# A change to a kernel

A Trainium2 kernel in raw Bass. Each change is traced through the code before it is run; then its result is given, and at the end why.

## The inputs

From the reference program:

~~~python
D_MODEL = 1024
BATCH = 1
SEQ = 256
DEPTH = 1
GRID_W = 64
CTX_LEN = 256
HEAD_DIM = 64
GLA_WIDTH = D_MODEL // 4
RWKV_WIDTH = D_MODEL // 4
SSD_WIDTH = D_MODEL - GLA_WIDTH - RWKV_WIDTH
GLA_HEADS = GLA_WIDTH // HEAD_DIM
GLA_DV = HEAD_DIM
GLA_DK = HEAD_DIM // 2
GLA_KEY_WIDTH = GLA_HEADS * GLA_DK
GLA_GATE_RANK = 16
GLA_GATE_TAU = 16.0
GLA_CHUNK = 16
RWKV_HEADS = RWKV_WIDTH // HEAD_DIM
RWKV_N = HEAD_DIM
RWKV_DECAY_RANK = 32
RWKV_A_RANK = 32
RWKV_GATE_RANK = 64
RWKV_DECAY_SCALE = 0.606531
RWKV_LN_EPS = 64e-5
SSD_HEADS = SSD_WIDTH // HEAD_DIM
SSD_P = HEAD_DIM
SSD_N = 128
SSD_GROUPS = 2
SSD_CONV = 4
SSD_CHUNK = 64
N_EXPERTS = 32
TOP_K = 4
D_FF = D_MODEL
SWIGLU_LIMIT = 7.0
SWIGLU_ALPHA = 1.702
NORM_EPS = 1e-6
GLA_COLS = 2 * GLA_KEY_WIDTH + 2 * GLA_WIDTH + 2 * GLA_GATE_RANK
RWKV_COLS = 3 * RWKV_WIDTH + 2 * RWKV_DECAY_RANK + RWKV_A_RANK + RWKV_GATE_RANK
SSD_XBC = SSD_WIDTH + 2 * SSD_GROUPS * SSD_N
IN_COLS = GLA_COLS + RWKV_COLS + SSD_COLS
~~~

The reference program's inputs, by name, type and shape:

~~~text
x: float32 [1, 256, 1024]
c: float32 [1, 1024]
ctx: float32 [1, 256, 1024]
c_ctx: float32 [1024]
w_ada: float32 [1, 1024, 6144]
b_ada: float32 [1, 6144]
norm1_g: float32 [1, 1024]
norm2_g: float32 [1, 1024]
w_in: float32 [1, 1024, 3280]
gla_gate_w: float32 [1, 2, 16, 128]
gla_gate_b: float32 [1, 2, 128]
gla_norm_g: float32 [1, 4, 64]
rw_mu: float32 [1, 2, 928]
rw_w0: float32 [1, 2, 256]
rw_w2: float32 [1, 2, 32, 256]
rw_a0: float32 [1, 256]
rw_a2: float32 [1, 32, 256]
rw_g2: float32 [1, 64, 256]
rw_kk: float32 [1, 256]
rw_ka: float32 [1, 256]
rw_rk: float32 [1, 4, 64]
rw_lnx_g: float32 [1, 4, 64]
rw_lnx_b: float32 [1, 4, 64]
ssd_conv_w: float32 [1, 4, 1024]
ssd_conv_b: float32 [1, 1024]
ssd_dt_bias: float32 [1, 2, 8]
ssd_a_log: float32 [1, 2, 8]
ssd_d: float32 [1, 8]
ssd_norm_g: float32 [1, 512]
w_out: float32 [1, 1024, 1024]
router_w: float32 [1, 1024, 32]
router_b: float32 [1, 32]
moe_w_gu: float32 [1, 32, 1024, 2048]
moe_b_gu: float32 [1, 32, 2048]
moe_w_down: float32 [1, 32, 1024, 1024]
moe_b_down: float32 [1, 32, 1024]
final_norm_g: float32 [1024]
~~~

## The kernel

This version passes the check below. Parts that the changes do not touch are left out, as marked.

~~~python
from contextlib import ExitStack
import concourse.bass as bass
import numpy as np
from concourse import mybir
from concourse.alu_op_type import AluOpType as ALU
F32 = mybir.dt.float32
I32 = mybir.dt.int32
ACT = mybir.ActivationFunctionType
P = 128
D, L, NT = 1024, 256, 512
KD = D // P
GRID_W = 64
DECAY = 0.606531
E, TOPK, FF, SLOTS = 32, 4, 1024, 64
LOWEST = -3.0e38
EXTRA = L * TOPK // SLOTS
# ... lines 17 to 24 left out
(C_ID, C_TI, C_ONE, C_TIB, C_TX, C_TXB, C_BTI, C_BTX, C_BTIB, C_BTXB, C_HEAD) = range(11)
# ... lines 26 to 30 left out
C_N = C_SMALL + 3
(S_LT, S_GT, S_LE, S_GE, S_ID) = range(5)
def constants():
# ... lines 34 to 45 left out
    last[:, 65] = (np.arange(P) // E + 1) * SLOTS
# ... lines 47 to 57 left out
        self.full, self.free, self.at = full, free, {}
# ... lines 59 to 66 left out
    def claim(self, pe, name):
        g, _, before, _ = self.at[name]
        if before > 0:
            pe.wait_ge(self.free[g], before)
    def filled(self, name, ins):
        ins.then_inc(self.full[self.at[name][0]], 1)
    def arrived(self, eng, name):
        g, value, _, _ = self.at[name]
        eng.wait_ge(self.full[g], value)
    def drained(self, name, ins):
        ins.then_inc(self.free[self.at[name][0]], 1)
    def partly(self, eng, name, parts):
        g, _, before, _ = self.at[name]
        eng.wait_ge(self.free[g], before + parts)
    def emptied(self, eng, name):
        g, _, _, after = self.at[name]
        eng.wait_ge(self.free[g], after)
def tile(c, lat=False, n=128):
    return ((c, n),), lat
PROJ = {
    "ll": ((((RW0 + 768, 96), (768, 32)), False),),
    "gq": (tile(0, True), tile(128)),
    "gv": (tile(256), tile(384)),
    "og": (tile(512, True), tile(640, True)),
    "B": (tile(SSD0 + 1024), tile(SSD0 + 1152)),
    "C": (tile(SSD0 + 1280, True), tile(SSD0 + 1408, True)),
    "xs0": (tile(SSD0 + 512), tile(SSD0 + 640)),
    "xs1": (tile(SSD0 + 768), tile(SSD0 + 896)),
    "z0": (tile(SSD0, True), tile(SSD0 + 128, True)),
    "z1": (tile(SSD0 + 256, True), tile(SSD0 + 384, True)),
    "rk": (tile(RW0 + 256), tile(RW0 + 384)),
    "rr": (tile(RW0, True), tile(RW0 + 128, True)),
    "sg": (tile(RW0 + 864, True, 64),),
    "rv": (tile(RW0 + 512), tile(RW0 + 640)),
}
W_GROUPS = [("ll", "gq"), ("gv", "og"), ("B", "C"), ("xs0", "xs1"), ("z0", "z1"), ("rk", "rr"), ("sg", "rv")]
def ranges_of(g):
    return [r for name in W_GROUPS[g] for ranges, _ in PROJ[name] for r in ranges]
def width_of(g):
    return sum(n for _, n in ranges_of(g))
def spots():
    at = {}
    for g, names in enumerate(W_GROUPS):
        col = 0
        for name in names:
            for j, (ranges, lat) in enumerate(PROJ[name]):
                m = sum(n for _, n in ranges)
                at[name, j] = (g, col, m, L if lat else NT)
                col += m
    return at
SPOTS = spots()
ADA_AFTER = {("ll", 0): 1, ("gq", 1): 2, ("gv", 0): 1, ("gv", 1): 1, ("og", 0): 1, ("og", 1): 1, ("B", 1): 1, ("z0", 0): 1,
             ("xs0", 1): 2, ("xs1", 0): 1, ("xs1", 1): 1, ("z0", 1): 1, ("z1", 0): 1, ("z1", 1): 1}
BUSY_ADA = 5
DOUBLINGS = 6
TILE_ORDER = ((0, 1, 2, 3), (1, 0, 3, 2))
def round_table():
    t = [("ada0", 4, 1), ("mt0", 4, 1)]
    t += [(f"h{i}", i % 2, 2) for i in range(4)]
    t += [("dtp", 2, 1), ("dt", 3, 1)]
    t += [("ll", 0, 2), ("gq", 1, 1), ("gz", 2, 1), ("gv", 0, 1), ("gk", 2, 1), ("gs", 3, 1), ("og", 1, 1), ("gvt", 2, 1), ("gc", 3, 1)]
    t += [("B", 0, 1), ("C", 1, 1), ("ada1", 4, 1), ("mt1", 4, 1), ("xs0", 0, 1), ("xs1", 1, 1), ("gS", 3, 1), ("z0", 0, 1), ("z1", 1, 1)]
    t += [(f"l{i}", 2, 1) for i in range(9)]
    t += [("Bt", 3, 1), ("sc", 0, 1), ("rk", 1, 1), ("cc", 3, 1), ("ada2", 4, 1), ("mt2", 4, 1), ("go", 3, 1), ("xst0", 2, 1), ("rr", 0, 1),
          ("gn", 3, 1), ("xst1", 2, 1), ("sg", 1, 1)]
    t += [("st", 1, 1), ("rv", 0, 1), ("rz0", 1, 1), ("rz1", 1, 1), ("ra", 1, 1), ("rkn", 0, 1), ("rg", 1, 1), ("rvt", 0, 1)]
    for q in range(4):
        t += [(f"dc{q}", 2, 4), (f"yp{q}", 3, 1)]
# ... lines 135 to 141 stand in the diff
    def both(name, bank, parts=1):
        t.extend((f"{name}{d}", bank(d), parts) for d in (0, 1))
    doubling = lambda d: 2 * d
    lower, upper = (lambda d: 4 + 2 * d), (lambda d: 5 + 2 * d)
    def prepare(s, part):
        if part == 0:
            both(f"cu{s}", upper)
        if part == 1:
            both(f"ab{s}", lower)
        if part == 2:
            both(f"ak{s}", lower)
        if part == 3:
            both(f"bk{s}", lower)
            both(f"at{s}", upper)
        if part == 4:
            both(f"bv{s}", lower)
    def conclude(s, part):
        if part == 0:
            both(f"qg{s}", lower)
        if part == 1:
            both(f"mt{s}", lower)
        if part == 2:
            both(f"nv{s}", lower)
        if part == 3 and s > 0:
            both(f"rs{2 * s}", lower)
        if part == 4 and s < 3:
            both(f"rs{2 * s + 1}", lower)
        if part == 5 and s >= 2:
            both(f"ol{s}", lower)
    for part in range(4):
        prepare(0, part)
    for s in range(4):
        for j in range(DOUBLINGS):
            both(f"D{j}{s}", doubling, 2)
        if s < 3:
            prepare(s + 1, 0)
        prepare(s, 4)
        if s:
            for part in range(5):
                conclude(s - 1, part)
        if s < 3:
            prepare(s + 1, 1)
            prepare(s + 1, 2)
            prepare(s + 1, 3)
        else:
            conclude(2, 5)
    for part in (0, 1, 2, 3, 5):
        conclude(3, part)
    t.append(("ro", 0, 1))
    return t
def hybrid_block(nc, a):
    with ExitStack() as ctx:
        sem = lambda name: ctx.enter_context(nc.semaphore(name))
        arena = ctx.enter_context(nc.sbuf_tensor("arena", [P, WORDS], F32))
        ints = ctx.enter_context(nc.sbuf_tensor("ints", [P, 2 * EXTRA + 8], I32))
        PS = ctx.enter_context(nc.psum_tensor("PS", [P, 8, 512], F32))
# ... lines 198 to 213 left out
        C = keep.take(C_N, P)
# ... lines 215 to 279 left out
        PLAIN, TURNED, SERIES = 0, 1, 2
# ... lines 281 to 314 left out
        h2k, hg = ma.take(2, D), ma.take(2, KD, 2 * SLOTS)
        bgrow = ma.take(FF)
        bdn, m5r, fgr = bgrow, hg[:, 1].rearrange("p k t -> p (k t)"), hg[:, 0].rearrange("p k t -> p (k t)")
        this_e = ma.take(SLOTS)
        gates, spos = ma.take(2, E), ma.take(2, E)
# ... lines 320 to 325 left out
        after = lambda first, n: Area(first.offset, first.offset + n)
# ... lines 327 to 329 left out
        act_, selw = biases.take(512), biases.take(2, 2, SLOTS)
        factors = after(W2A, 1024)
        ye, actT = factors.take(512), factors.take(4, 2, SLOTS)
        rows = after(csil, 768)
        SW, sel = rows.take(2, L), rows.take(2, 2 * SLOTS)
        gT = after(rtw, 256).take(L)
        small_masks = after(C[:, C_SMALL, :], 256)
        rt1, rt2 = small_masks.take(2, E), small_masks.take(2, E)
        left = small_masks.take(2, E + 4)
        BD = slice(64, 64 + E)
        r2 = sgm[:, 0:L]
        partial = glu[:, 0:L]
        msk3 = act_[:, 0:192].rearrange("p (a b) -> p a b", a=2)
# ... lines 343 to 348 left out
        R = Rounds(round_table(), full, free)
# ... lines 350 to 355 left out
        late_in = sem("late_in")
# ... lines 357 to 374 left out
        rt_max, rt_exp, mask_ready, gates_ready, onehot_ready = named("rt_max rt_exp mask_ready gates_ready onehot_ready")
        sel_ready, selw_ready, gathered, hg_ready, glu_ready, sig_ready, act_ready = named(
            "sel_ready selw_ready gathered hg_ready glu_ready sig_ready act_ready")
        ye_ready, selT_done, sw_ready, scattered, bias_gated = named("ye_ready selT_done sw_ready scattered bias_gated")
        actT_done, actT_ready, te_ready, extra_pos = named("actT_done actT_ready te_ready extra_pos")
        f_sq, f_var, fg_ready, out_ready, out_done = named("f_sq f_var fg_ready out_ready out_done")
        def pair(name, n=1024):
            g = R.group(name)
            if g == 4:
                return PS[:, 7, 0:min(n, 512)]
            return PS[:, 2 * g:2 * g + 2, :].rearrange("p a b -> p (a b)")[:, 0:n]
        def bank_of(name):
            return PS[:, 2 * R.group(name) + 1, :]
        def o_of(h):
            return h % 2 * 2 + h // 2
        def bank(name, n=512):
# ... lines 391 to 398 left out
        def small_mask(i, *shape):
            m = C[:, C_SMALL:C_SMALL + 3, :].rearrange("p a b -> p (a b)")[:, 64 * i:64 * i + 64]
# ... lines 401 to 413 left out
        def Cb(i, n=1):
            return C[:, i:i + n, :].rearrange("p a b -> p (a b)")
# ... lines 416 to 432 left out
        place, before = {}, {}
# ... lines 434 to 456 left out
        def _(sp):
# ... lines 458 to 460 left out
            def load_ada(n):
                s = place["ada", n][0]
                slot_wait("ada", n)
                if n < 8:
                    first = arena[:, slots[s].offset:slots[s].offset + 4096]
                    sp.dma_start(first, a["ada_first"][n // 2].rearrange("p k c -> p (k c)")).then_inc(slot_full[s], 16)
# ... lines 467 to 492 left out
            for x in range(2):
                sp.dma_start(bgrow[32 * x:32 * x + E, :], a["moe_b_gu"][0, :, FF * x:FF * x + FF]).then_inc(late_in, 16)
            sp.dma_start(bdn[BD, 0:D], a["moe_b_down"][0]).then_inc(late_in, 16)
# ... lines 496 to 498 left out
            for q in range(PER * GROUP):
# ... lines 500 to 510 left out
                elif r == 7:
                    R.arrived(sp, "hk0")
                    R.arrived(sp, "hk1")
# ... lines 514 to 520 left out
            R.emptied(sp, "lst")
# ... lines 522 to 606 left out
        def _(act):
            steps = [0]
            def step(ins):
                ins.then_inc(act_step, 1)
                steps[0] += 1
# ... lines 612 to 639 left out
            conv = {"B": (BT, 4, NT), "C": (CT, 6, L), "xs0": (xsT[:, 0:2, :], 0, NT), "xs1": (xsT[:, 2:4, :], 2, NT)}
# ... lines 641 to 693 left out
            conv_start("C")
            level_exp(3)
            conv_end("B")
            conv_end("C")
# ... lines 698 to 810 left out
            act.activation(small[:, 44:45], Cb(C_ONE)[:, 0:1], ACT.Ln)
            R.emptied(act, "rv2")
            inverse_root(bon_tmp, bon_tmp).then_inc(root_ready, 1)
            act.activation(small[:, 44:45], Cb(C_ONE)[:, 0:1], ACT.Ln)
# ... lines 815 to 818 left out
            R.drained("m5", act.copy(m5r[BD, :], pair("m5")[BD, :]))
# ... lines 820 to 830 left out
            R.arrived(act, "hk0")
            R.drained("hk0", act.copy(by_parity(h2k[:, 0, :]), in_pairs(pair("hk0"))))
            R.arrived(act, "hk1")
            R.drained("hk1", act.copy(by_parity(h2k[:, 1, :]), in_pairs(pair("hk1"))))
            act.activation(small[:, 44:45], Cb(C_ONE)[:, 0:1], ACT.Sigmoid)
            def copy_gathered(half, count, buffer, bank):
                act.wait_ge(gathered, count)
                act.copy(hg[:, buffer, 4 * half:4 * half + 4, :].rearrange("p k t -> p (k t)"), PS[:, bank, :]).then_inc(hg_ready, 1)
# ... lines 839 to 856 left out
            def extra_expert(j):
                n = j + E
                act.wait_ge(gathered, j + (E + 1))
                act.copy(hg[:, 1, 0:4, :].rearrange("p k t -> p (k t)"), PS[:, 2, :]).then_inc(hg_ready, 1)
# ... lines 861 to 874 left out
            R.emptied(act, "lst")
# ... lines 876 to 901 left out
        def _(dve):
            steps = [0]
            def step(ins):
                ins.then_inc(vec_step, 1)
                steps[0] += 1
# ... lines 907 to 971 left out
            conv = {"B": (BT, 4, NT), "C": (CT, 6, L), "xs0": (xsT[:, 0:2, :], 0, NT), "xs1": (xsT[:, 2:4, :], 2, NT)}
# ... lines 973 to 1028 left out
            convolve(1, "C")
# ... lines 1030 to 1302 left out
                for j in range(4):
                    k = 4 * i + j
                    ins = dve.scalar_tensor_tensor(out=xT[:, k, :], in0=pair(f"w{i}")[:, L * j:L * j + L], scalar=mod[:, 16 + k, 0:1],
                                                   in1=xT[:, k, :], op0=ALU.mult, op1=ALU.add)
                    if j < 3:
                        step(ins)
                R.drained(f"w{i}", ins)
                settle()
                R.emptied(dve, f"w{i}")
                half = flat(xT[:, 4 * i:4 * i + 4, :])
                dve.tensor_tensor(sq2[:, 4 * L * i:4 * L * i + 4 * L], half, half, ALU.mult).then_inc(squares_ready, 1)
            R.arrived(dve, "n2")
            R.drained("n2", dve.tensor_scalar(r2, pair("n2", L), 1.0 / D, EPS, ALU.mult, ALU.add))
            dve.wait_ge(root_ready, 3)
            for k in range(KD):
                dve.scalar_tensor_tensor(out=h2T[:, k, :], in0=xT[:, k, :], scalar=A2[:, k:k + 1], in1=r2,
                                         op0=ALU.mult, op1=ALU.mult).then_inc(h2_scaled, 1)
            step(dve.memset(wide[:, :, E:], LOWEST))
            R.arrived(dve, "rt")
            R.drained("rt", dve.tensor_copy(partial, pair("rt", L)))
            R.arrived(dve, "rs")
            R.drained("rs", dve.tensor_tensor(lgt, pair("rs", 64).rearrange("p (a b) -> p a b", a=2), rbb.unsqueeze(1).to_broadcast([P, 2, E]), ALU.add))
            R.emptied(dve, "rs")
            for i in range(2):
                step(dve.max(top8[:, i, :], lgt[:, i, :]))
            settle()
            step(dve.memset(top8[:, :, TOPK:8], LOWEST))
            bce = lambda c: c.to_broadcast([P, 2, E])
            dve.tensor_tensor(rt1, lgt, bce(top8[:, :, 0:1]), ALU.subtract).then_inc(rt_max, 1)
            settle()
            for i in range(2):
                step(dve.match_replace(out=left[:, i, :], in_to_replace=top8[:, i, :], in_values=wide[:, i, :], imm_value=-LOWEST))
            settle()
            dve.tensor_tensor(rt2, left[:, :, 0:E], lgt, ALU.not_equal).then_inc(mask_ready, 1)
            dve.wait_ge(mask_ready, 1)
            dve.tensor_copy(msk3.rearrange("p a (r e) -> p a r e", r=3), rt2.unsqueeze(2).to_broadcast([P, 2, 3, E])).then_inc(mask_ready, 1)
            dve.wait_ge(rt_exp, 1)
            run(dve.tensor_tensor(gates, rt1, rt2, ALU.mult))
            run(dve.tensor_reduce(small[:, 34:36], gates, mybir.AxisListType.X, ALU.add))
            run(dve.reciprocal(small[:, 34:36], small[:, 34:36]))
            dve.tensor_tensor(gates, gates, bce(small[:, 34:36].unsqueeze(2)), ALU.mult).then_inc(gates_ready, 1)
            R.arrived(dve, "pos")
            R.drained("pos", dve.scalar_tensor_tensor(out=spos, in0=pair("pos", 64).rearrange("p (a b) -> p a b", a=2), scalar=1.0, in1=rt2, op0=ALU.add, op1=ALU.mult))
            R.emptied(dve, "pos")
            run(dve.tensor_scalar(spos, spos, -1.0, None, ALU.add))
            slot_ids = C[:, C_IOTA, :][:, 0:SLOTS]
            def select_pair(first):
                for i in range(2):
                    for b in range(2):
# ... lines 1352 to 1363 stand in the diff
                                            ALU.is_equal, ALU.mult)
                    ins.then_inc(selw_ready, 1)
                dve.tensor_copy(this_e[0:2 * E, :], lastc[0:2 * E, bass.ds(e + 96, 1)].to_broadcast([2 * E, SLOTS])).then_inc(te_ready, 1)
            def pos_of(e):
                return lambda i: spos[:, i, bass.ds(e, 1)]
            def activate(n, up_done):
                up_done()
                for half in range(2):
                    cols = slice(256 * half, 256 * half + 256)
                    at = n * 4 + 2 * half
                    by_rest = lambda ap: ap[:, cols].rearrange("p (k q) -> p q k", k=2)
                    of_half = lambda x: PS[:, x, :].rearrange("p (q k) -> p q k", k=4)[:, :, 2 * half:2 * half + 2]
                    dve.tensor_scalar(by_rest(glu), of_half(0), LIMIT, None, ALU.min).then_inc(glu_ready, 1)
                    dve.tensor_scalar(by_rest(lin), of_half(1), LIMIT, -LIMIT, ALU.min, ALU.max).then_inc(moe_vec, 1)
                    dve.wait_ge(glu_ready, n * 2 + (half + 1))
                    dve.wait_ge(moe_vec, at + 1)
                    dve.scalar_tensor_tensor(out=lin[:, cols], in0=lin[:, cols], scalar=1.0, in1=glu[:, cols], op0=ALU.add, op1=ALU.mult).then_inc(moe_vec, 1)
                    dve.wait_ge(moe_vec, at + 2)
                    dve.wait_ge(sig_ready, n * 2 + (half + 1))
                    dve.tensor_tensor(act_[:, cols], lin[:, cols], sgm[:, cols], ALU.mult).then_inc(act_ready, 1)
            def expert(m, i, weighs, selects, closing=None):
                n = m * GROUP + i
                def up_done():
                    r, used = ring_at(m, i, 3)
                    dve.wait_ge(ring_free[r], used + 1)
                activate(n, up_done)
                if weighs:
                    dve.wait_ge(selT_done, n + 1)
                    weigh_tokens(n + 1, pos_of(n + 1))
                if selects:
                    dve.wait_ge(gathered, n + 3)
                    select_pair(n + 3)
                if closing:
                    closing()
                r, used = ring_at(m, i, 5)
                dve.wait_ge(ring_free[r], used + 1)
                dve.tensor_tensor(ye, PS[:, 3, :], m5h, ALU.mult).then_inc(ye_ready, 1)
            def extra_expert(j, e):
                dve.wait_ge(selT_done, j + E)
                for i in range(2):
                    dve.tensor_scalar(xpos[:, i:i + 1], spos[:, i, bass.ds(e, 1)], ibase[:, bass.ds(j + E, 1)], None, ALU.subtract).then_inc(extra_pos, 1)
                dve.wait_ge(extra_pos, j * 2 + 2)
                for i in range(2):
                    dve.tensor_scalar(sel[:, i, 0:SLOTS], slot_ids, xpos[:, i:i + 1], None, ALU.is_equal).then_inc(sel_ready, 1)
                weigh_tokens(e, lambda i: xpos[:, i:i + 1])
                def up_done():
                    r, used = extra_at(j, 3)
                    dve.wait_ge(ring_free[r], used + 1)
                activate(j + E, up_done)
# ... lines 1413 to 1416 left out
            dve.wait_ge(late_in, 48)
            R.emptied(dve, "m5")
            dve.tensor_tensor(bdn[BD, :], bdn[BD, :], m5r[BD, :], ALU.mult).then_inc(bias_gated, 1)
            dve.wait_ge(gathered, 2)
            select_pair(2)
            def overflow_places():
                R.arrived(dve, "idx")
                R.drained("idx", dve.tensor_copy(cd[:, 1:2], pair("idx", 1)[0:96, :]))
                R.emptied(dve, "idx")
                dve.tensor_scalar(onehot[0:96, :], lastc[0:96, 0:EXTRA], cd[:, 1:2], cd[:, 0:1], ALU.is_equal, ALU.mult).then_inc(onehot_ready, 1)
            def overflow_list():
                R.arrived(dve, "lst")
                step(dve.tensor_copy(ints[:, 0:1], pair("lst", 1)))
                step(dve.tensor_copy(ints[:, 8:8 + EXTRA], pair("lst", 64)[:, 16:16 + EXTRA]))
                dve.wait_ge(zeroed, 2)
                R.drained("lst", dve.tensor_copy(ibase[:, E:E + EXTRA], pair("lst", 64)[:, 32:32 + EXTRA]))
# ... lines 1433 to 1441 left out
            R.emptied(dve, "lst")
# ... lines 1443 to 1456 left out
        def _(pe):
            owed = []
            def mm(out, lhsT, rhs, start=True, stop=True, skip=False):
                ins = pe.matmul(out, lhsT, rhs, start=start, stop=stop, skip_group_check=skip)
                return ins
# ... lines 1462 to 1465 left out
            def stay_busy(name, n):
                for _ in range(n):
                    pe.matmul(pair(name)[:, 0:P], ident, ident, start=True, stop=True)
            ident = Cb(C_ID)
            pe.wait_ge(ident_in, 16)
            pe.wait_ge(silu_c, 1)
            def modulation(n):
# ... lines 1473 to 1477 left out
                for j in range(4):
                    at = slots[s].offset + 512 * j + (2048 * (n % 2) if n < 8 else 0)
                    ins = mm(pair(f"ada{i}")[32 * j:32 * j + 32, 0:512], csil[:, n % 8, :], arena[:, at:at + 512],
                             start=n % 8 == 0, stop=n % 8 == 7, skip=True)
# ... lines 1482 to 1489 left out
            def modulation_columns(i):
                R.emptied(pe, f"ada{i}")
                R.claim(pe, f"mt{i}")
                for c in range(4):
                    ins = pe.transpose(pair(f"mt{i}")[:, c * P:c * P + P], modrow[:, c * P:c * P + P], ident)
# ... lines 1495 to 1519 left out
            for k in range(KD):
                j = k % 4
                w = dtw_and_next[:, 16 * k:16 * k + 32]
                ins = mm(pair("dtp")[32 * j:32 * j + 32, 0:512], w, hT[:, k, :], start=k < 4, stop=k >= 4, skip=True)
# ... lines 1524 to 1527 left out
            for t in range(4):
                ins = mm(pair("dt")[:, 16 * t:16 * t + 16], dt_quarters[:, t * P:t * P + P], C[:, C_IOTA, 80:96])
# ... lines 1530 to 1573 left out
            def values_by_token(name):
                R.claim(pe, name)
                src = gvT if name == "gvt" else vT
                for t in range(4):
                    for c in range(2):
                        ins = pe.transpose(pair(name)[:, 256 * t + c * P:256 * t + c * P + P], src[:, c, t * P:t * P + P], ident)
                R.filled(name, ins)
            def inputs_by_token(i):
                R.claim(pe, f"xst{i}")
                for t in range(2):
                    for c in range(4):
                        ins = pe.transpose(pair(f"xst{i}")[:, 512 * t + c * P:512 * t + c * P + P],
                                           xsT[:, c, (2 * i + t) * P:(2 * i + t + 1) * P], ident)
# ... lines 1587 to 1598 left out
            for t in range(2):
                ins = pe.transpose(pair("gk")[:, t * P:t * P + P], gkc[:, t * P:t * P + P], ident)
# ... lines 1601 to 1604 left out
            for t, d, terms in ((0, 0, ((C_TXB, 0), (C_ONE, 1))), (0, 1, ((C_TX, 0),)), (1, 0, ((C_TXB, 1),)), (1, 1, ((C_TX, 1), (C_ONE, 0)))):
# ... lines 1606 to 1613 left out
            for d, (u1, u2, m1, m2, lo) in enumerate(((2, 3, C_TI, C_TI, P), (3, 2, C_ONE, C_TIB, 0))):
# ... lines 1615 to 1622 left out
            project_in("C", 0)
            project_in("C", 1)
# ... lines 1625 to 1659 left out
            for t in range(2):
                for g in range(2):
                    ins = pe.transpose(pair("Bt")[:, 256 * t + g * P:256 * t + g * P + P], BT[:, g, t * P:t * P + P], ident)
# ... lines 1663 to 1676 left out
            sums = [(0, F, ((C_TXB, 0), (C_ONE, 1))), (0, Bw, ((C_TX, 0),)), (1, F, ((C_TXB, 1),)), (1, Bw, ((C_TX, 1), (C_ONE, 0))),
                    (2, F, ((C_TI, 2),)), (2, Bw, ((C_TIB, 2), (C_ONE, 3))), (3, F, ((C_TI, 3), (C_ONE, 2))), (3, Bw, ((C_TIB, 3),))]
# ... lines 1679 to 1688 left out
            for q in range(2):
                for p in range(2):
                    h = 2 * q + p
                    for t in range(2):
                        mm(pair("go")[64 * p:64 * p + 64, 256 * q:256 * q + 256], gvk[:, 2 + t, 64 * h:64 * h + 64], att[:, h, t, :],
                           start=t == 0, stop=False, skip=True)
                for d in range(2):
                    ins = mm(pair("go")[:, 256 * q:256 * q + 256], gSt[:, d, P * q:P * q + P], qI[:, d, :], start=False, stop=d == 1, skip=True)
# ... lines 1697 to 1706 left out
            def running_sums(q):
                name = f"dc{q}"
                R.claim(pe, name)
                for hh in range(2):
                    h = 2 * q + hh
                    out = pair(name)[:, 512 * hh:512 * hh + 512]
                    for d, (u1, u2, m1, m2, lo) in enumerate(((2, 3, C_TI, C_TI, P), (3, 2, C_ONE, C_TIB, 0))):
# ... lines 1714 to 1717 left out
            def head_pair(q):
                R.claim(pe, f"yp{q}")
                for hh in range(2):
# ... lines 1721 to 1725 left out
                    mm(out[:, 0:256], x2_, w[:, 0:256], stop=False, skip=True)
                    mm(out[:, 128:256], x3_, w[:, 256:384], start=False, stop=False, skip=True)
                    mm(out[:, 0:128], x2_, w[:, 384:512], start=False, stop=False, skip=True)
                    mm(out[:, 0:256], x3_, w[:, 512:768], start=False, stop=False, skip=True)
                    mm(out[:, 0:256], Sst[:, 0, 64 * h:64 * h + 64], ci[:, 0:256], start=False, stop=False, skip=True)
                    ins = mm(out[:, 0:256], Sst[:, 1, 64 * h:64 * h + 64], ci[:, 256:512], start=False, skip=True)
# ... lines 1732 to 1817 left out
            def tokens(s):
                for d in range(2):
# ... lines 1820 to 1822 left out
                    for x, src in enumerate((beh[d], kah[d])):
                        for c in range(2):
                            ins = pe.transpose(bank(name)[:, 256 * x + c * P:256 * x + c * P + P], src[:, c, :], ident)
                    Q.filled(name, ins)
                for d in range(2):
# ... lines 1828 to 1830 left out
                    for c in range(2):
                        ins = pe.transpose(bank(name)[:, c * P:c * P + P], AR[d][:, s % 2, c, :, 0, :], ident)
# ... lines 1833 to 1843 left out
            def double(s, j, d):
# ... lines 1845 to 1854 left out
                for r, u in tiles:
                    mm(out(r, u)[:, :, SERIES, :], ident[halves(r), halves(r)], XT[d][halves(r), s % 2, u, :, SERIES, :], stop=False, skip=True)
                for m in range(2):
                    if j < DOUBLINGS - 1:
                        for r, u in tiles:
                            x = XT[d][halves(r), s % 2, u, m]
                            mm(out(r, u)[:, m, PLAIN, :], x[:, TURNED, :], x[:, PLAIN, :], start=False, stop=False, skip=True)
                    first = TURNED if j < DOUBLINGS - 2 else SERIES
                    for r, u in tiles:
                        x = XT[d][halves(r), s % 2, u, m]
                        ins = mm(out(r, u)[:, m, first:SERIES + 1, :], x[:, PLAIN, :], x[:, first:SERIES + 1, :], start=False, stop=m == 1, skip=True)
# ... lines 1866 to 1892 left out
            def updates(s):
                for d in range(2):
# ... lines 1895 to 1897 left out
                    for c in range(2):
                        for x in range(2):
                            for p in range(2):
                                for q in range(2):
                                    h = 2 * c + p
                                    mv = QG[d][halves(q), o_of(h), 0, :] if x else Vt[halves(q), tt, 64 * h:64 * h + 64]
                                    ins = mm(out[halves(p), q, 64 * c:64 * c + 64], bt_of(s, d, 1 - x, q, h), mv, start=x == 0, stop=x == 1, skip=True)
# ... lines 1905 to 1915 left out
            def outputs(s):
                for d in range(2):
# ... lines 1918 to 1920 left out
                    for c in range(2):
# ... lines 1922 to 1925 left out
                        for x in range(2):
                            for p in range(2):
                                for q in range(2):
                                    h = 2 * c + p
                                    st = QG[d][halves(q), o_of(h), 0, :] if x else Vt[halves(q), tt, 64 * h:64 * h + 64]
                                    ins = mm(out[halves(p), q, P + 64 * c:P + 64 * c + 64], st, (mb if x else mk)[d][halves(q), s - 2, o_of(h), :],
                                             start=x == 0, stop=x == 1, skip=True)
# ... lines 1933 to 1939 left out
            for g in range(2):
                for t in range(2):
                    ins = mm(pair("sn")[:, 256 * g:256 * g + 256], Cb(C_ONE), ssq[:, 2 * g + t, :], start=t == 0, stop=t == 1)
# ... lines 1943 to 1987 left out
            for tt in (2, 3):
                for q in range(2):
                    for c in range(2):
                        at = L * c + P * (tt - 2) + 64 * q
                        for d in range(2):
                            s = TILE_ORDER[d].index(tt)
                            i = 2 * s + (q if d == 0 else 1 - q)
                            for p in range(2):
                                ins = mm(bank("ro")[halves(p), at:at + 64], state(d, i)[halves(p), c, :], rhop[d][halves(p), s - 2, q, c, :],
                                         start=d == 0, stop=d == 1, skip=True)
            Q.filled("ro", ins)
            def project(i, tiles_k):
                for k in tiles_k:
                    s, nth = place["out", k // 2]
                    if i == 0 and k % 2 == 0:
                        pe.wait_ge(slot_full[s], 16 * nth)
                    w = slots[s].rearrange("p (k c) -> p k c", k=2)[:, k % 2, :]
                    for j in range(4):
                        m = 4 * i + j
                        ins = mm(pair(f"w{i}")[:, L * j:L * j + L], w[:, m * P:m * P + P], cat[:, k, :],
                                 start=k == 4 and j % 2 == 0, stop=k == 3, skip=True)
                return ins
            R.claim(pe, "w0")
            project(0, (4, 5, 6))
            Q.emptied(pe, "ro")
            R.claim(pe, "rm")
            R.filled("rm", mm(pair("rm", 512), Cb(C_HEAD), oT.rearrange("p a b -> p (a b)")))
            project(0, (7,))
            pe.wait_ge(squares_ready, 1)
            R.claim(pe, "rv2")
            R.filled("rv2", mm(pair("rv2", 512), Cb(C_HEAD), osq))
            project(0, (0, 1))
            R.claim(pe, "w1")
            project(1, (4, 5, 6, 7, 0, 1))
            pe.wait_ge(cat_ready, 1)
            R.filled("w0", project(0, (2, 3)))
            R.filled("w1", project(1, (2, 3)))
            owed.extend(slot_free[2 + n] for n in range(4))
            def spread_columns(dst, columns):
                for k in range(KD):
                    ins = mm(dst[:, k * P:k * P + P], columns(k).to_broadcast([P, P]), ident)
                    if k < KD - 1:
                        pay(ins)
                return ins
            def block_squares(i):
                pe.wait_ge(squares_ready, 2 + i)
                for k in range(4 * i, 4 * i + 4):
                    ins = mm(pair("n2", L), Cb(C_ONE), sq2[:, L * k:L * k + L], start=k == 0, stop=k == 7)
                return ins
            R.claim(pe, "n2")
            block_squares(0)
            R.claim(pe, "m5")
            R.filled("m5", spread_columns(pair("m5"), lambda k: mod[:, 40 + k, 0:1]))
            R.filled("n2", block_squares(1))
            def residual(t):
                R.claim(pe, f"xk{t}")
                for k in range(KD):
                    ins = mm(pair(f"xk{t}")[:, k * P:k * P + P], xT[:, k, t * P:t * P + P], ident, start=k % 4 == 0, stop=False, skip=True)
                R.filled(f"xk{t}", ins)
            def by_token(t):
                R.claim(pe, f"hk{t}")
                for k in range(KD):
# ... lines 2050 to 2055 stand in the diff
                j = k % 4
                ins = mm(pair("rt")[32 * j:32 * j + 32, 0:L], rtw[:, k, :], h2T[:, k, :], start=k < 4, stop=k >= 4, skip=True)
            R.filled("rt", ins)
            R.emptied(pe, "rt")
            R.claim(pe, "rs")
# ... lines 2061 to 2080 stand in the diff
                for t in ts:
                    for half in range(2):
                        rows = slice(64 * half, 64 * half + 64)
                        ins = mm(PS[:, 4 + 2 * t + half, :], SW[rows, buffer, t * P:t * P + P], ye[rows, :], start=False, stop=last, skip=True)
                return ins
            def weighted_bias(t):
                pe.wait_ge(bias_gated, 1)
                for half in range(2):
                    mm(PS[:, 4 + 2 * t + half, :], gT[BD, t * P:t * P + P], bdn[BD, 512 * half:512 * half + 512], start=False, stop=False, skip=True)
            def keep_warm(n):
                for _ in range(n):
                    mm(PS[:, 2, 0:P], ident, ident)
            def gather(half, bank):
                for k in range(4):
# ... lines 2095 to 2105 stand in the diff
                            ins = mm(PS[64 * half:64 * half + 64, x, :], hidden(k),
                                     w[:, 1024 * x + 512 * half:1024 * x + 512 * half + 512], start=k == 0, stop=k == 7, skip=True)
                    if k % 2 == 1:
                        ins.then_inc(ring_free[r], 1)
                    if k == 0:
                        between()
                    if k == 3:
                        pe.wait_ge(te_ready, n + 1)
                        for x in range(2):
                            for half in range(2):
                                mm(PS[64 * half:64 * half + 64, x, :], this_e[32 * x:32 * x + E, :],
                                   bgrow[32 * x:32 * x + E, 512 * half:512 * half + 512], start=False, stop=False, skip=True)
            def select_back(n):
                pe.wait_ge(selw_ready, n * 2 + 2)
                for t in range(2):
                    ins = pe.transpose(PS[:, 3, t * P:t * P + P], selw[:, t, :, :].rearrange("p a b -> p (a b)"), ident)
                ins.then_inc(selT_done, 1)
            def turn(n, half, dst):
                pe.wait_ge(act_ready, n * 2 + (half + 1))
                if half == 0:
                    pe.wait_ge(sw_ready, n + 2)
                for c in range(2):
                    ins = pe.transpose(dst[:, c * P:c * P + P], act_[:, (2 * half + c) * P:(2 * half + c + 1) * P], ident)
                ins.then_inc(actT_done, 1)
            def down(n, at, between=None):
                for h in range(2):
                    r, used = at(4 + h)
                    pe.wait_ge(ring_full[r], used * 16 + 16)
                    w = ring[r].rearrange("p (k c) -> p k c", k=4)
                    for k in range(4):
                        if h == 0 and k % 2 == 0:
                            pe.wait_ge(actT_ready, n * 2 + (k // 2 + 1))
                        for half in range(2):
                            ins = mm(PS[64 * half:64 * half + 64, 3, :], actT[:, k, h, :], w[:, k, 512 * half:512 * half + 512],
                                     start=h == 0 and k == 0, stop=h == 1 and k == 3, skip=True)
                    ins.then_inc(ring_free[r], 1)
                    if h == 0 and between:
                        between()
            def expert(m, i, gathers, opening=None, closing=None):
                n = m * GROUP + i
                at = lambda s: ring_at(m, i, s)
                first = isinstance(m, int) and n == 0
                def scatter_before():
                    if not first:
                        pe.wait_ge(ye_ready, n + 1)
                        pe.wait_ge(sw_ready, n + 1)
# ... lines 2152 to 2159 stand in the diff
                    scatter((i + 1) % 2, (1,))
                turn(n, 0, PS[:, 3, 0:256])
                if closing:
                    closing()
                if gathers:
                    if i % 2 == 0:
                        pe.wait_ge(sel_ready, n * 2 + 8)
                    pe.wait_ge(hg_ready, n + 2)
                    gather(i % 2, 2)
                turn(n, 1, PS[:, 0, 0:256])
                down(n, at, final_gains if isinstance(m, int) and n == E - 1 else None)
            def final_gains():
                spread_columns(PS[:, 0:2, :].rearrange("p a b -> p (a b)"), lambda k: pc[:, 80 + k:81 + k]).then_inc(fg_ready, 1)
            def extra_expert(j):
                n = j + E
                at = lambda s: extra_at(j, s)
                pe.wait_ge(ye_ready, n + 1)
                pe.wait_ge(sw_ready, n + 1)
                scatter(1, (0, 1))
                select_back(n)
                pe.wait_ge(sel_ready, j * 2 + (2 * E + 2))
                for k in range(KD):
                    for t in range(2):
                        ins = mm(PS[:, 2, SLOTS * k:SLOTS * k + SLOTS], h2k[:, t, k * P:k * P + P], sel[:, t, 0:SLOTS], start=t == 0, stop=t == 1)
                ins.then_inc(gathered, 1)
                pe.wait_ge(hg_ready, j + (E + 1))
                packed = hg[:, 1, 0:4, :].rearrange("p k t -> p (k t)")
                up(n, at, lambda k: packed[:, SLOTS * k:SLOTS * k + SLOTS], lambda: None)
# ... lines 2188 to 2203 stand in the diff
                keep_warm(12)
                pe.wait_ge(onehot_ready, 1)
# ... lines 2206 to 2216 stand in the diff
            expert(0, 2, True)
            expert(0, 3, True)
            with pe.Fori(1, LAST) as m:
                for i in range(GROUP):
                    expert(m, i, True)
            for i in range(GROUP):
                expert(LAST, i, i < 2, None, (None, None, overflow_places, overflow_list)[i])
            R.emptied(pe, "lst")
            extra = pe.value_load(ints[0:1, 0:1], min_val=0, max_val=EXTRA)
            with pe.If(extra > 0):
                pe.wait_ge(fg_ready, 2)
                with pe.Fori(0, extra) as j:
                    extra_expert(j)
            pe.wait_ge(ye_ready, extra + (E + 1))
            pe.wait_ge(sw_ready, extra + (E + 1))
            for t in range(2):
                scatter(1, (t,), last=True).then_inc(scattered, 1)
_KEPT = ["moe_w_gu", "moe_b_gu", "moe_w_down", "moe_b_down"]
def lay_out(inputs):
    one = {name: np.asarray(value)[0] for name, value in inputs.items() if name not in ("c", "c_ctx", "final_norm_g")}
    rows = lambda v: np.asarray(v).reshape(-1, P)
    def padded(v):
        r = np.zeros((1, P), np.float32)
        r[0, :v.shape[0]] = v
        return r
    columns = [rows(one["b_ada"]), rows(inputs["c"]), rows(inputs["c_ctx"]), rows(one["norm1_g"]), rows(one["norm2_g"]),
               rows(inputs["final_norm_g"])]
    for mu in one["rw_mu"]:
        columns += [rows(mu[0:768]), padded(mu[768:864]), padded(mu[864:928])]
    columns += [rows(one[n]) for n in ("rw_a0", "rw_kk", "rw_ka", "rw_rk", "rw_lnx_g", "rw_lnx_b", "ssd_conv_w", "ssd_conv_b",
                                       "ssd_norm_g", "gla_norm_g")]
    spread = lambda v: np.broadcast_to(np.asarray(v).reshape(1, -1), (P, np.asarray(v).size))
    params = np.concatenate([np.concatenate(columns, 0).T, spread(one["ssd_d"])], 1)
    by_rows = lambda w: w.reshape(KD, P, -1).transpose(1, 0, 2)
    w2a, gw, g2 = np.zeros((P, 512), np.float32), np.zeros((P, 256), np.float32), np.zeros((P, 256), np.float32)
    for d in range(2):
        w2a[32 * d:32 * d + 32, 256 * d:256 * d + 256] = one["rw_w2"][d]
        gw[96 + 16 * d:112 + 16 * d, P * d:P * d + P] = one["gla_gate_w"][d]
    w2a[64:96, 0:256] = one["rw_a2"]
    g2[0:64] = one["rw_g2"]
    w_in, w_ada = one["w_in"], one["w_ada"]
    flat = lambda w: by_rows(w).reshape(P, -1)
    mats = np.concatenate([spread(one["rw_w0"]), spread(one["gla_gate_b"]), spread(one["ssd_dt_bias"]), spread(one["ssd_a_log"]),
                           spread(one["router_b"]), w2a, gw, g2, flat(w_in[:, DT0:DT0 + 16]), flat(one["router_w"])], 1)
    tokens = np.concatenate([one["ctx"], one["x"]], 0).reshape(4, P, D).transpose(1, 0, 2)
    xT = one["x"].T.reshape(KD, P, L).transpose(1, 0, 2)
    ada = by_rows(w_ada)
    laid = dict(consts=constants(), params=params, mats=mats, tokens=tokens, xT=xT,
                ada_first=np.stack([ada[:, 2 * m:2 * m + 2, 0:2048] for m in range(4)]),
# ... lines 2266 to 2284 left out
~~~

## The check

Each version is built for the chip and then run in the instruction-level simulator with its race detector on. The run must end, and the outputs must be finite and agree with the reference within bounds. A version can fail by a data race, a semaphore race, a deadlock, NaN or inf, wrong values, a read of memory that it has not written, or a refusal by the build. The simulator fills memory that was never written with NaN and refuses most reads of bytes that still belong to an earlier tile. The race detector takes semaphore waits and drains, with what follows from them, as order. Queue order serves between TensorE's matmuls and transposes, except in the row-tile case below; on another engine it does not order a compute instruction's write after an earlier compute instruction's read, whatever the distance. It also counts as data races, when nothing orders them, two engines on one PSUM bank and 32-partition quadrant, reads included; two matmuls from different row tiles of one tiling mode into one bank and quadrant; and two Pool instructions in which different Q7 cores both read or both write the same 16 partitions, the cores being counted from each operand's start partition. A wait on an engine's compute instruction covers its earlier compute instructions. Most reads of SBUF or PSUM bytes last written under another tensor's name are refused, padding included.

## Change 1, to the kernel above

~~~diff
--- before.py
+++ after.py
@@ -135,7 +135,7 @@
     t += [("sn", 3, 1), ("rb", 1, 1)]
     t += [("rm", 1, 1), ("rv2", 2, 1)]
     t += [("w0", 3, 1), ("w1", 0, 1), ("m5", 1, 1), ("n2", 3, 1), ("xk0", 2, 0), ("xk1", 3, 0), ("rt", 0, 1), ("rs", 1, 1),
-          ("hk0", 0, 1), ("hk1", 1, 1), ("pos", 0, 1), ("gt", 0, 1), ("cnd", 0, 1), ("idx", 1, 1), ("lst", 1, 1)]
+          ("hk0", 0, 1), ("pos", 1, 1), ("hk1", 0, 1), ("gt", 0, 1), ("idx", 1, 1), ("lst", 1, 1)]
     return t
 def rwkv_round_table():
     t = []
@@ -1352,12 +1352,11 @@
                         ins = dve.tensor_scalar(sel[:, i, SLOTS * b:SLOTS * b + SLOTS], slot_ids, spos[:, i, bass.ds(first + b, 1)], None, ALU.is_equal)
                         ins.then_inc(sel_ready, 1)
             select_pair(0)
-            R.arrived(dve, "gt")
-            R.drained("gt", dve.tensor_copy(gT[BD, :], bank_of("gt")[BD, 0:L]))
             cd = cand[0:96, :]
             lastc = C[:, C_IOTA, :]
-            R.arrived(dve, "cnd")
-            R.drained("cnd", dve.tensor_scalar(cd[:, 0:1], pair("cnd", 1)[0:96, :], lastc[0:96, 66:67], None, ALU.is_gt))
+            R.arrived(dve, "gt")
+            step(dve.tensor_scalar(cd[:, 0:1], pair("gt", 1)[0:96, :], lastc[0:96, 66:67], None, ALU.is_gt))
+            R.drained("gt", dve.tensor_copy(gT[BD, :], bank_of("gt")[BD, 0:L]))
             def weigh_tokens(e, pos):
                 for i in range(2):
                     ins = dve.tensor_scalar(selw[:, i, :, :], slot_ids.unsqueeze(1).to_broadcast([P, 2, SLOTS]), pos(i), gates[:, i, bass.ds(e, 1)],
@@ -2050,6 +2049,7 @@
                     ins = pe.transpose(pair(f"hk{t}")[:, k * P:k * P + P], h2T[:, k, t * P:t * P + P], ident)
                 R.filled(f"hk{t}", ins)
             residual(0)
+            residual(1)
             R.claim(pe, "rt")
             for k in range(KD):
                 pe.wait_ge(h2_ready, k + 1)
@@ -2061,20 +2061,13 @@
             for t in range(2):
                 ins = mm(pair("rs")[:, E * t:E * t + E], partial[:, t * P:t * P + P], C[:, C_IOTA, 96:128])
             R.filled("rs", ins)
-            residual(1)
             by_token(0)
-            by_token(1)
             R.claim(pe, "pos")
             pe.wait_ge(mask_ready, 1)
             mm(pair("pos")[:, 0:E], Cb(C_TX), rt2[:, 0, :])
             mm(pair("pos")[:, E:2 * E], Cb(C_ONE), rt2[:, 0, :], stop=False)
             R.filled("pos", mm(pair("pos")[:, E:2 * E], Cb(C_TX), rt2[:, 1, :], start=False))
-            R.claim(pe, "gt")
-            pe.wait_ge(late_in, 48)
-            pe.wait_ge(gates_ready, 1)
-            for t in range(2):
-                ins = mm(bank_of("gt")[BD, t * P:t * P + P], gates[:, t, :], ident, skip=True)
-            R.filled("gt", ins)
+            by_token(1)
             for name in ("m5", "n2", "hk0", "hk1"):
                 R.emptied(pe, name)
             def scatter(buffer, ts, last=False):
@@ -2095,11 +2088,13 @@
                     for t in range(2):
                         ins = mm(PS[:, bank, P * k:P * k + P], h2k[:, t, (4 * half + k) * P:(4 * half + k) * P + P], sel[:, t, :], start=t == 0, stop=t == 1)
                 ins.then_inc(gathered, 1)
-            def up(n, at, hidden, between):
+            def up(n, at, hidden, between, by_halves=False):
                 for k in range(KD):
                     r, used = at(k // 2)
                     if k % 2 == 0:
                         pe.wait_ge(ring_full[r], used * 16 + 16)
+                    if by_halves and k == 4:
+                        pe.wait_ge(hg_ready, n + 2)
                     w = ring[r][:, 2048 * (k % 2):2048 * (k % 2) + 2048]
                     for x in range(2):
                         for half in range(2):
@@ -2152,8 +2147,8 @@
                         scatter((i + 1) % 2, (0,))
                     select_back(n)
                 if i % 2 == 0:
-                    pe.wait_ge(hg_ready, n + 2)
-                up(n, at, lambda k: hg[:, i // 2, k, SLOTS * (i % 2):SLOTS * (i % 2) + SLOTS], scatter_before)
+                    pe.wait_ge(hg_ready, n + (1 if first else 2))
+                up(n, at, lambda k: hg[:, i // 2, k, SLOTS * (i % 2):SLOTS * (i % 2) + SLOTS], scatter_before, first)
                 if opening:
                     opening()
                 if not first:
@@ -2188,16 +2183,19 @@
                 turn(n, 0, PS[:, 3, 0:256])
                 turn(n, 1, PS[:, 0, 0:256])
                 down(n, at)
-            def overflow_counts():
+            def gates_by_expert():
+                R.claim(pe, "gt")
                 pe.wait_ge(mask_ready, 2)
-                R.claim(pe, "cnd")
                 for t in range(2):
-                    ins = mm(pair("cnd")[0:96, 0:1], msk3[:, t, :], C[:, C_ONE, 0:1], start=t == 0, stop=t == 1)
-                R.filled("cnd", ins)
+                    mm(pair("gt")[0:96, 0:1], msk3[:, t, :], C[:, C_ONE, 0:1], start=t == 0, stop=t == 1)
+                pe.wait_ge(late_in, 48)
+                pe.wait_ge(gates_ready, 1)
+                for t in range(2):
+                    ins = mm(bank_of("gt")[BD, t * P:t * P + P], gates[:, t, :], ident, skip=True)
+                R.filled("gt", ins)
             def overflow_places():
                 keep_warm(12)
                 R.claim(pe, "idx")
-                R.emptied(pe, "cnd")
                 R.filled("idx", mm(pair("idx")[0:96, 0:1], C[0:96, C_TX, 0:96], cand[0:96, 0:1]))
             def overflow_list():
                 R.claim(pe, "lst")
@@ -2206,11 +2204,12 @@
                 mm(pair("lst")[:, 0:1], C[0:96, C_ONE, :], cand[0:96, 0:1])
                 mm(pair("lst")[:, 16:32], C[0:96, C_IOTA, 64:65].to_broadcast([96, P]), onehot[0:96, :])
                 R.filled("lst", mm(pair("lst")[:, 32:48], C[0:96, C_IOTA, 65:66].to_broadcast([96, P]), onehot[0:96, :]))
+            R.emptied(pe, "pos")
             pe.wait_ge(sel_ready, 4)
             gather(0, 2)
-            overflow_counts()
+            gates_by_expert()
             gather(1, 3)
-            R.emptied(pe, "cnd")
+            R.emptied(pe, "gt")
             LAST = E // GROUP - 1
             expert(0, 0, True, lambda: weighted_bias(0))
             expert(0, 1, True, lambda: weighted_bias(1))
~~~

### Trace

1. The hunks in order.
- Round table: "cnd" goes; "pos" moves to group 1 (banks 2, 3), "hk1" to group 0 (banks 0, 1); "gt" stays in group 0. Group 0 becomes w1, rt, hk0, hk1, gt; group 1 becomes m5, rs, pos, idx, lst.
- DVE: the `is_gt` compare into `cd[:, 0:1]` now reads `pair("gt", 1)` (bank 0) and is a `step`; the `gT` copy from bank 1 follows and drains "gt".
- PE: `residual(1)` (banks 6, 7) moves before "rt".
- PE: `by_token(1)` moves after "pos"; the "gt" block leaves this place.
- `up` gains `by_halves`, with a wait for `hg_ready` at k == 4.
- `expert`: the wait before `up` is `hg_ready >= 1` instead of 2 for the first expert.
- `overflow_counts` becomes `gates_by_expert`, which fills both banks of "gt"; `R.emptied(pe, "cnd")` leaves `overflow_places`.
- PE adds `R.emptied(pe, "pos")` before the gathers, and `R.emptied(pe, "gt")` replaces that of "cnd".

2. Group counts. Do PE fills follow the table? Group 0 on PE: w1, rt, hk0, hk1, then gt inside `gates_by_expert`. Group 1: m5, rs, pos, idx, lst. Both match. The SP waits for "hk0" and "hk1" use `full[0]`, whose value only grows, so they are met after `by_token(1)`.

3. `residual(1)` early. Bank 6 held "n2". `R.claim(pe, "xk1")` waits for the drain of n2, which is the DVE `tensor_scalar(r2, ...)`. PE filled n2 before either residual, and that DVE line needs only n2. There is no cycle. xT was final at `squares_ready` 3, which `block_squares(1)` awaited. Banks 6 and 7 are not used again until the scatters.

4. "hk1" in group 0. Its claim waits for hk0's drain, the ACT copy into `h2k[:, 0, :]`. Could ACT be stuck before it? Its printed lines there are the m5 copy and `R.arrived(act, "hk0")`; lines 820 to 830 are left out. The names suggest the router exponent between `rt_max` and `rt_exp`, and DVE gives `rt_max` after rs, before PE needs anything later. Nothing printed closes a cycle.

5. "pos" in bank 2. The claim waits for rs's drain. DVE drains pos after `R.arrived(dve, "pos")`. `gather(0, 2)` then overwrites bank 2, and `R.emptied(pe, "pos")` stands before it. PE meets `sel_ready >= 4` from `select_pair(0)`, which DVE issues before it waits for "gt". So `gather(0, 2)` and then `gates_by_expert` can proceed without a deadlock.

6. "gt" contents. The claim waits for hk1's drain, so banks 0 and 1 are free. The mask counts go to bank 0 partitions 0 to 95, column 0; the gates go to bank 1 partitions 64 to 95, two column ranges of 128. One fill on the last matmul covers both, since matmuls complete in program order per the Trainium skill's tensor engine page. `mask_ready >= 2` covers `msk3`, `gates_ready` covers `gates`, and `late_in >= 48` still precedes the bgrow read in `up`.

7. DVE side of gt. The compare reads bank 0, then the copy reads bank 1 and increments `free[0]`. `R.emptied(pe, "gt")` precedes the first `up`, which writes banks 0 and 1; a wait on the copy covers the earlier compare. The same wait covers `cand[0:96, 0:1]` for the idx matmul, so the dropped "cnd" wait is replaced. The extra `step` raises both the semaphore and the Python count.

8. The shortened wait for expert 0. `pe.wait_ge(hg_ready, n + (1 if first else 2))` is `hg_ready >= 1`. `hidden(k)` reads `hg[:, 0, k, 0:64]`; k 0 to 3 come from ACT's copy of half 0 (bank 2, count 1), k 4 to 7 from half 1 (bank 3, count 2). The k == 4 wait, `hg_ready >= 2`, covers the SBUF reads of the second half. For hg itself the split holds.

9. What else did the old `hg_ready >= 2` protect? `gather(1, 3)` leaves half 1 in bank 3, and ACT empties it with `act.copy(hg[...], PS[:, bank, :])`, the second `hg_ready` increment. What does PE write into bank 3 before k == 4? In `up`, `if k == 0: between()` runs `scatter_before`. For n = 0 the `if not first` part is skipped, but `select_back(n)` stands outside it. It does `pe.wait_ge(selw_ready, 2)` and then `pe.transpose(PS[:, 3, t * P:t * P + P], ...)`: bank 3, columns 0 to 255, all four quadrants.

10. Is another line ordering that write after ACT's copy? Between `gather(1, 3)` and `select_back(0)` PE meets: `free[0]` for gt, drained by DVE from a fill issued before `gather(1, 3)`; `hg_ready >= 1`, only ACT's bank 2 copy; `ring_full`, a weight DMA; and `selw_ready >= 2`. The last comes from DVE's `weigh_tokens(0, ...)`, whose operands are `slot_ids`, `spos` and `gates`, none of them from ACT's second copy. The call for expert 0 is probably in omitted lines 1413 to 1416; no printed reason makes it wait for `hg_ready`. DVE's later `gathered >= 2` wait concerns PE's progress, not ACT's.

11. Real values: `gathered` reaches 2 when `gather(1, 3)` ends; ACT then starts a copy of 512 columns from bank 3. PE needs just four up matmuls of k = 0 and already available `selw` before it transposes into bank 3. The `hg_ready >= 2` wait stands three k steps after that write. ACT read and TensorE write of the same bank, same quadrants and same bytes are unordered. The Trainium skill's PSUM page calls this a collision that hardware does not arbitrate, with wrong data for the reader.

12. Middle and last trips. For n = 1 the i % 2 test skips the wait, with hg_ready already 2 or more. For n = 2 the wait is 4, as before. Steady gathers use bank 2, and `first` is false in the loop, so only expert 0 is affected. `turn(0, 0, PS[:, 3, 0:256])` comes after k == 4 and is covered.

13. Weighing. The regrouping and the merged "gt" round hold on the printed lines. The split wait leaves bank 3 unprotected against `select_back(0)`: a PSUM race on every schedule for an order-based detector. Wrong values could follow from it, but the race is met first. The only doubt is an unseen DVE wait before the first `weigh_tokens`. The forecast is a data race.

Verdict before the run: it fails with a data race (chance of passing: 7 in 100).

### Result

The version failed with a data race.

~~~text
PsumBankConflict: PSUM bank conflict (core 0): Activation READ(PS) and the earlier PE WRITE(PS) both use PSUM bank 3, partitions 0-31, and nothing orders them: the earlier instruction is PE instruction #2451 and engine Activation is only synchronized with PE instructions through #2445.
Prior Instruction I-5577 :  PE Matmult out=[dt.float32@PS_set+1664:[[4096, 128], [1, 128]]] in=[dt.float32@arena_set:[[53152, 128], [1, 128]], dt.float32@arena_set+4010:[[53152, 128], [1, 128]]] start_tensor_calc=True stop_tensor_calc=True is_transpose=True tile_size=(128, 128) tile_position=(0, 0)  update:S[selT_done]++1
Current Instruction I-985 : ACT TensorCopy wait:S[gathered]>=2 out=[dt.float32@arena_set+41902:[[53152, 128], [1, 512]]] in=[dt.float32@PS_set+1536:[[4096, 128], [1, 512]]]  update:S[hg_ready]++1
~~~

## Trying a fix

Steps 9 to 11 found this: PE #2451, updating `selT_done`, is the `select_back(0)` transpose into bank 3 (offset 1664 = 1536 + 128), and the Activation read waiting for `gathered` >= 2 is the second-half copy. For expert 0 the transpose must follow `hg_ready` >= 2.

~~~diff
--- before.py
+++ after.py
@@ -2103,5 +2103,5 @@
                     if k % 2 == 1:
                         ins.then_inc(ring_free[r], 1)
-                    if k == 0:
+                    if k == (4 if by_halves else 0):
                         between()
                     if k == 3:
~~~

For expert 0, `select_back(0)` now follows the k == 4 wait for `hg_ready` >= 2, so the copy has left bank 3, and the halves stay split. The `te_ready` wait at k == 3 now precedes the transpose; `weigh_tokens` gives it without `selT_done`, so no cycle appears on printed lines. Other experts keep k == 0. The remaining risk is a fault of the regrouped rounds in left-out lines, hidden until now. Chance of passing: 88 in 100.

The patched version passed the check.

The run confirms that the patched order passes the whole check; the regrouped rounds passed with it and were not tested alone, and the patched version was not run on a chip. The patch cures the fault. It keeps the split start for expert 0 and gives up letting `select_back(0)` go ahead of the `up` matmuls for k 1 to 4. The call of `weigh_tokens` for expert 0, on which the `te_ready` argument rests, is in left-out lines; no deadlock arose in the check. The forecast's doubt over left-out lines did not show in the check.

## Why change 1 failed

The rule, from the check and the Trainium skill's PSUM page, is that accesses by two engines to one bank and quadrant need an order. Before the change, the `hg_ready` >= `n + 2` wait ahead of `up` gave it to `select_back(0)`. A chip would be exposed too: it does not arbitrate, so colliding reads can be wrong, and an early transpose overwrites gathered data. The chip case was not run.

The trace in hindsight. The forecast before the run of change 1 was right. Steps 9 to 11 decided it, by asking what the removed wait had guarded besides `hg`. One side remark in step 3 is false: "Banks 6 and 7 are not used again until the scatters". `weighted_bias(1)` writes banks 6 and 7 as the opening of expert 1, before `scatter(..., (1,))` first reaches them; this is harmless to the finding. Step 4 rested on left-out ACT lines, and step 10 guessed where the first `weigh_tokens` call stands. The message settles step 13's doubt about an unseen wait, since it reports the two accesses as unordered. The patched version passed, so step 13's acceptance of the regrouping met no contradiction.

To carry over. When a wait for copied data is split so that the consumer starts on the first half, list every access that the old wait held back, callbacks included, and check whether any touches a PSUM bank and quadrant from which the second half is still being copied, with nothing else that orders it after the copy.
